# A change to a kernel

A Trainium2 kernel in raw Bass. Each change is traced through the code before it is run; then its result is given, and at the end why.

## The inputs

From the reference program:

~~~python
D_MODEL = 1024
BATCH = 1
SEQ = 256
DEPTH = 2
N_A = DEPTH // 2
N_B = DEPTH - N_A
N_META = 16
POOL_WINDOWS = (2, 4, 8, 16)
N_POOL_GROUPS = len(POOL_WINDOWS)
POOL_GROUP_DIM = D_MODEL // N_POOL_GROUPS
MAX_WINDOW = max(POOL_WINDOWS)
N_HEADS = 8
QK_NOPE_DIM = 128
QK_ROPE_DIM = 64
V_HEAD_DIM = 128
Q_LORA_RANK = 384
KV_LORA_RANK = 256
ROPE_THETA = 10000.0
ATTN_SCALE = (QK_NOPE_DIM + QK_ROPE_DIM) ** -0.5
Q_BLOCK = 128
N_EXPERT_GROUPS = 4
EXPERTS_PER_GROUP = 8
N_EXPERTS = N_EXPERT_GROUPS * EXPERTS_PER_GROUP
TOP_K_IN_GROUP = 2
D_EXPERT = 256
MOE_GROUP_ROWS = 256
RMS_EPS = 1e-6
NEG_INF = -1e30
D_FF = 2816
NORM_EPS = 1e-6
NSA_HEADS = 8
NSA_KV_HEADS = 2
NSA_GROUP = NSA_HEADS // NSA_KV_HEADS
NSA_HEAD_DIM = 64
CMP_BLOCK = 32
CMP_STRIDE = 16
SEL_BLOCK = 64
SEL_TOPK = 16
WINDOW = 512
FORCE_SCORE = 1e4
SSD_HEADS = 16
SSD_HEAD_DIM = 64
SSD_D_INNER = SSD_HEADS * SSD_HEAD_DIM
SSD_GROUPS = 2
SSD_STATE = 128
SSD_CONV = 4
SSD_CHUNK = 128
SSD_NORM_EPS = 1e-5
def setup_inputs(seed=0):
    out = dict(first_inputs(seed))
    for name, value in second_inputs(seed + 1).items():
        if name != "x":
            out[name + "_2"] = value
    return out
def setup_inputs(seed=0):
    import zlib
    import numpy as np
    out = dict(_drawn_inputs(seed))
    spreads = {}
    factors = {'b_q_norm': 3.362,
     'router_g_bias': 3.202,
     'a_cmp_pe_k_2': 191.128,
     'a_cmp_pe_v_2': 8.0,
     'c_w1_2': 8.0,
     'c_w2_2': 8.0,
     'c_ln_b_2': 5.739,
     'c_k_k_2': 7.438}
    for name, (base, spread) in spreads.items():
        noise = np.random.default_rng([zlib.crc32(name.encode()), seed]).standard_normal(out[name].shape)
        drawn = base * np.exp(spread * noise) if base else spread * noise
        out[name] = __import__('jax').numpy.asarray(drawn.astype(out[name].dtype))
    for name, factor in factors.items():
        out[name] = (out[name] * factor).astype(out[name].dtype)
    return out
~~~

## The kernel

This version passes the check below. Parts that the changes do not touch are left out, as marked.

~~~python
import math
from contextlib import ExitStack
import numpy as np
import concourse.bass as bass
from concourse import mybir
F32 = mybir.dt.float32
F32R = mybir.dt.float32r
ALU = mybir.AluOpType
ACT = mybir.ActivationFunctionType
AX = mybir.AxisListType.X
P = 128
D = 1024
KT = D // P
SEQ = 256
N_META = 16
L1 = SEQ + N_META
Q_TILES_1 = [(0, 128), (128, 128), (256, 16)]
NEG = -1e30
EPS = [1e-6, 1e-5, 64e-5, 4e-6]
# ... lines 20 to 30 left out
N_EXP = N_GROUPS * PER_GROUP
TURNS = N_EXP // 4
D_EXP = 256
# ... lines 34 to 38 left out
HD = 64
CMP_BLOCK = 32
# ... lines 41 to 58 left out
C_ID, C_ONE, C_CAUSAL, C_TRI, C_ROT, C_HEAD = 0, 128, 256, 384, 512, 640
# ... lines 60 to 112 left out
UNIT = 2048
# ... lines 114 to 147 left out
    gu = np.concatenate([g, u], axis=2)
# ... lines 149 to 153 left out
    gu = np.concatenate([g, u], axis=4)
    dn = np.asarray(down).reshape(TURNS, 4, D_EXP // P, P, 2, 512).transpose(0, 4, 2, 3, 1, 5)
# ... lines 156 to 164 left out
    first = [np.concatenate([i[f"a_cmp_w1_{kind}_2"][0].reshape(CMP_BLOCK, HD, HD).transpose(1, 0, 2).reshape(HD, -1)] * 2) for kind in "kv"]
# ... lines 166 to 226 left out
    for layer in range(2):
# ... lines 228 to 251 left out
        self.sem = nc.alloc_semaphore(name)
# ... lines 253 to 256 left out
    def at(self, n):
        return self.sem, self.base + n
    def one(self):
        self.given += 1
        return self.sem, 1
# ... lines 262 to 271 left out
        self.units, at = [], {}
# ... lines 273 to 286 left out
        self.slot, self.before, self.turn = [], [], []
# ... lines 288 to 302 left out
    def free(self, u, at):
        self.freed_by[u] = at
    def arrived(self, u):
        return self.loaded[self.slot[u]], 16 * self.turn[u]
    def buf(self, u):
        _, _, rows, n = self.units[u]
        if self.slot[u] < SLOTS:
            return self.W[0:rows, self.slot[u], 0:n]
        if self.slot[u] < SLOTS + EXTRA:
            return self.extra[0:rows, self.slot[u] - SLOTS, 0:n]
        return self.borrowed[self.slot[u] - SLOTS - EXTRA][0][0:rows, 0:n]
# ... lines 314 to 335 left out
        self.sq = nc.alloc_sbuf_tensor("sq", [P, KT, L1], F32)
        self.rs = nc.alloc_sbuf_tensor("rs", [P, 2, L1], F32)
# ... lines 338 to 340 left out
        self.ps = nc.alloc_psum_tensor("ps", [P, 8, 512], F32)
        self.small = nc.alloc_sbuf_tensor("small", [P, 8], F32)
        self.eps = nc.alloc_sbuf_tensor("eps", [P, len(EPS)], F32)
        self.dve_step, self.act_step = Signal(nc, "dve_step"), Signal(nc, "act_step")
    def sig(self, name):
        if name not in self.signals:
            self.signals[name] = self.spare.pop() if self.spare else Signal(self.nc, name)
        return self.signals[name].begin()
# ... lines 349 to 356 left out
    def con(self, at, n=P):
        return self.cst[:, at:at + n]
    def col(self, name, i=0, n=1):
        at = VEC_AT[name] + i
        return self.vec[:, at:at + n]
def link(eng, signal, instruction):
    instruction.then_inc(*signal.one())
    eng.wait_ge(*signal.now())
# ... lines 365 to 367 left out
        self.name, self.x, self.store, self.T, self.token_tiles, self.by, self.after, self.onto = name, x, store, T, tiles, by, after, onto
# ... lines 369 to 377 left out
        self.K, self.group = K, group
        self.loads = [(g, b) for g in group for b in range(len(g.loads))]
    def run(self, before, banks=8):
        K, nc, S = self.K, self.K.nc, self.K.stream
        made = K.sig("lin_made")
        stored = {"vector": K.sig("lin_stored_v"), "scalar": K.sig("lin_stored_s")}
        units = [S.take(g.name, b) for g, b in self.loads]
# ... lines 385 to 447 left out
def pool_mixer(K):
    nc, I, S = K.nc, K.ins, K.stream
    gt = KT // POOL_G
    band_unit, w_unit = S.take("pool_band"), S.take("pool_w")
    with ExitStack() as ctx:
# ... lines 453 to 465 left out
        eps_set, squared_a, squared_v, rooted, inverse = (K.sig(n) for n in ("eps_set", "squared", "squared_v", "rooted", "inverse"))
        scaled, mixed, stored_a, stored_v, made = (K.sig(n) for n in ("scaled", "mixed", "tile_stored_a", "tile_stored", "tile_made"))
# ... lines 468 to 513 left out
        def _(act):
            eps = K.eps[:, EPS.index(1e-6):EPS.index(1e-6) + 1]
# ... lines 516 to 553 left out
            def add(g):
                for m in range(g * gt, (g + 1) * gt):
                    dve.wait_ge(*made.at(m + 1))
                    nc.vector.scalar_tensor_tensor(out=K.h[:, m], in0=K.ps[:, m, 0:L1], scalar=K.col("a_scale", m),
                                                   in1=K.h[:, m], op0=ALU.mult, op1=ALU.add)
# ... lines 559 to 567 left out
def first_of(dve, K, mask, score, top):
    nc, n = K.nc, mask.shape[2]
    iota = K.con(C_IOTA + 8 - n, n).rearrange("p (a n) -> p a n", a=1).to_broadcast([P, 3, n])
    link(dve, K.dve_step, nc.vector.tensor_tensor(score, mask, iota, ALU.mult))
# ... lines 572 to 577 stand in the diff
        def sb(name, shape, dt=F32):
            return ctx.enter_context(nc.sbuf_tensor(f"{name}_{layer}", shape, dt))
        gate, pos = sb("gate", [P, 3, N_EXP]), sb("pos", [P, 3, N_EXP])
        count = sb("count", [1, 1], mybir.dt.int32)
        xh, xl, xr = sb("xh", [P, 2, D], F32R), sb("xl", [P, 2, D], F32R), sb("xr", [REST, D], F32R)
        small = sb("small", [P, 3, 64])
        S.extra = sb("w_extra", [P, EXTRA, UNIT])
        counted, placed, priced = K.sig("counted"), K.sig("pos_ready"), K.sig("gates_ready")
        x_taken, xl_made = K.sig("x_taken"), K.sig("xl_made")
        routing = route(K, layer, ctx, gain, small, gate, pos, count, (xh, xl, xr), counted, placed, priced, x_taken, xl_made)
        flat = lambda buf: buf[:].rearrange("p k t -> p (k t)")
        S.borrowed = [(flat(K.sq), routing["squares_read"])]
        gu_done, dn_done = K.sig("experts_gu_done"), K.sig("experts_dn_done")
        gu, dn = {}, {}
        for what, j in MOE_ORDER:
            u = S.take(f"moe_{what}_{layer}", j)
            if what == "gu":
                gu[j] = u
                S.free(u, gu_done.at(j + 1))
# ... lines 597 to 604 stand in the diff
            S.advance(sp)
        @block.tensor
        def _(pe):
# ... lines 608 to 614 stand in the diff
                in_slots["tensor"](pe)
        @block.scalar
        def _(act):
# ... lines 618 to 624 stand in the diff
                in_slots["scalar"](act)
        @block.vector
# ... lines 627 to 636 left out
        S.extra, S.borrowed = None, []
def route(K, layer, ctx, gain, small, gate, pos, count, x, counted, placed, priced, x_taken, xl_made):
    nc, S_ = K.nc, K.stream
    nr = N_GROUPS + N_EXP
    xh, xl, xr = x
# ... lines 642 to 645 left out
    bias = S_.buf(unit)[:, KT * 64:]
# ... lines 647 to 649 left out
    scaled, squared, summed, rooted = K.sig("scaled"), K.sig("squared"), K.sig("summed"), K.sig("rooted")
# ... lines 651 to 707 left out
        eps = EPS.index(1e-6)
# ... lines 709 to 723 left out
    def vector(dve, build_first):
# ... lines 725 to 727 left out
        S = lambda a, b: small[:, :, a:b]
# ... lines 729 to 765 left out
        def low(half):
# ... lines 767 to 790 left out
        do(v.tensor_tensor(S(24, 32), S(48, 56), S(62, 63).to_broadcast([P, 3, 8]), ALU.mult))
        do(v.tensor_tensor(S(32, 40), S(32, 40), S(24, 32), ALU.add))
# ... lines 793 to 799 stand in the diff
    def sb(name, shape, dt=F32):
        return ctx.enter_context(nc.sbuf_tensor(f"{name}_{layer}", shape, dt))
    sel, selr = sb("sel", [P, 2, 2, P], F32R), sb("sel_rest", [REST, 2, P], F32R)
    of_quad, gate_of = sb("slot_gates", [P, 4]), sb("slot_gate", [P, 2, 1])
    xg = sb("xg", [P, 2, KT, P])
    spread = sb("spread", [P, 2, L1], F32R)
    sil, hid = sb("slot_sil", [P, 2, D_EXP]), sb("slot_hid", [P, 2, D_EXP])
    hidT = sb("slot_hidT", [P, 2, ET, P])
    yt = sb("slot_y", [P, 2, D], F32R)
    s = lambda name: Signal(nc, f"slot_{name}_{layer}")
    sel_made, gate_ready, x_made, xg_a, xg_v = s("sel"), s("gated"), s("x_made"), s("xg_a"), s("xg_v")
    spread_made, spread_taken = s("spread"), s("spread_out")
# ... lines 812 to 839 stand in the diff
            for t, (t0, tn) in enumerate(Q_TILES_1):
                mm = nc.tensor.matmul(K.ps[:, 3, 288:292], onehot[t], gate[0:tn, t, 4 * i:4 * i + 4], start=t == 0, stop=t == 2)
            mm.then_inc(spread_made.sem, 1)
        def gate_up(i, ks):
            for k in ks:
                pe.wait_ge(*S.arrived(gu[KT * i + k]))
                w = S.buf(gu[KT * i + k])
                for j in range(4):
                    R = slice(j * CAP, (j + 1) * CAP)
                    mm = nc.tensor.matmul(K.ps[R, i % 2, :], xg[:, i % 2, k, R], w[:, j * 512:(j + 1) * 512],
                                          start=k == 0, stop=k == KT - 1, tile_position=(0, j * CAP))
# ... lines 851 to 857 stand in the diff
        def down(i):
# ... lines 859 to 872 left out
        def by_token(i, ms):
            pe.wait_ge(y_split.sem, 2 * i + 1 + ms[0] // 4)
            pe.wait_ge(spread_taken.sem, i + 1)
            for m in ms:
                if KT * i + m >= 2:
                    pe.wait_ge(added.sem, KT * i + m - 1)
# ... lines 879 to 923 stand in the diff
                nc.scalar.activation(sil[:, (i - 1) % 2], K.ps[:, (i - 1) % 2, 0:D_EXP], ACT.Silu).then_inc(silu_made.sem, 1)
                for half in range(2):
                    act.wait_ge(*dn_done.at(4 * i - 2 + 2 * half))
                    if i >= 2:
                        act.wait_ge(back.sem, KT * (i - 2) + 4 * half + 4)
# ... lines 929 to 940 stand in the diff
        column = lambda ap, tn: ap.rearrange("p (e a) -> p e a", a=1).to_broadcast([tn, 4, CAP])
        def choose(i):
            if i >= 2:
                dve.wait_ge(spread_made.sem, i - 1)
# ... lines 945 to 950 left out
            last.then_inc(sel_made.sem, 1)
        def price(i):
            dve.wait_ge(spread_taken.sem, i + 1)
            v.tensor_tensor(of_quad[:], of_quad[:], K.con(C_QUAD, 4), ALU.mult).then_inc(gate_ready.sem, 1)
            dve.wait_ge(gate_ready.sem, 2 * i + 1)
# ... lines 956 to 962 stand in the diff
            dve.wait_ge(y_taken.sem, 2 * i + 1 + half)
            v.tensor_tensor(yt[:, 1, at], K.ps[:, 4 + half], yt[:, 0, at], ALU.subtract).then_inc(y_split.sem, 1)
        if first:
# ... lines 966 to 972 stand in the diff
                dve.wait_ge(silu_made.sem, i)
                v.scalar_tensor_tensor(out=hid[:, (i - 1) % 2], in0=sil[:, (i - 1) % 2], scalar=gate_of[:, (i - 1) % 2],
                                       in1=K.ps[:, (i - 1) % 2, D_EXP:2 * D_EXP], op0=ALU.mult, op1=ALU.mult).then_inc(hid_made.sem, 1)
                dve.wait_ge(hid_turned.sem, i)
                v.tensor_copy(hidT[:, (i - 1) % 2], K.ps[:, 2, 0:ET * P].rearrange("p (m c) -> p m c", m=ET)).then_inc(hidT_made.sem, 1)
# ... lines 978 to 981 left out
            if i:
# ... lines 983 to 985 left out
                for m in range(KT):
                    if (i, m) == (TURNS, 4):
# ... lines 988 to 997 stand in the diff
        return ctx.enter_context(nc.sbuf_tensor(f"{name}_{layer}", shape, F32))
# ... lines 999 to 1001 left out
    hid, sil = [tiles[ET * j:ET * (j + 1)] for j in range(4)], tiles[4 * ET:5 * ET]
# ... lines 1003 to 1005 left out
    silu_made, gated = sg("silu_made"), sg("gated")
    gate_up_ready = lambda i, j: (gu_made.sem, 3 * i + j + 1) if j < 3 else gu_done.at(KT * (i + 1))
# ... lines 1008 to 1014 stand in the diff
            mm = nc.tensor.transpose(K.ps[0:N_EXP, 7, t0:t0 + tn], gate[0:tn, i], K.cst[0:tn, C_ID:C_ID + tn])
        mm.then_inc(turned.sem, 1)
        pe.wait_ge(copied.sem, 1)
        def gate_up(i, j):
# ... lines 1019 to 1034 left out
        for n, (i, half, j, m) in enumerate(downs):
# ... lines 1036 to 1041 left out
            for k in range(ET):
# ... lines 1043 to 1046 left out
                if n % 16 == 15:
                    mm.then_inc(dn_done.sem, 1)
            if n % 16 < 15:
                mm.then_inc(d_made.sem, 1)
    def scalar(act):
        for e in range(N_EXP):
            act.wait_ge(*gate_up_ready(*divmod(e, 4)))
# ... lines 1054 to 1060 stand in the diff
            last = nc.vector.tensor_tensor(K.xn[:, k], K.xn[:, k], K.ps[:, 6, 0:L1], ALU.mult)
        last.then_inc(copied.sem, 1)
        def hidden(e):
            dve.wait_ge(gate_spread.sem, e + 1)
            dve.wait_ge(*gate_up_ready(*divmod(e, 4)))
            for m in range(ET):
                dve.wait_ge(silu_made.sem, ET * e + m + 1)
                nc.vector.tensor_tensor(sil[m], sil[m], K.ps[:, 7, 0:L1], ALU.mult).then_inc(gated.sem, 1)
                dve.wait_ge(gated.sem, ET * e + m + 1)
                nc.vector.tensor_tensor(hid[e % 4][m], sil[m], K.ps[:, 2 + m, 0:L1], ALU.mult).then_inc(hid_made.sem, 1)
        for n, (i, half, j, m) in enumerate(downs):
# ... lines 1072 to 1106 left out
def project_heads(K, oT):
    nc, S = K.nc, K.stream
    parts, half_unit, n = 3, UNIT // 2, KT // 2
    with ExitStack() as ctx:
# ... lines 1111 to 1114 left out
        units = [S.take("b_w_o", u) for u in range(n)]
        x_high, x_split, w_high, w_split, made = K.sig("x_high"), K.sig("x_split"), K.sig("w_high"), K.sig("w_split"), K.sig("lin_made")
# ... lines 1117 to 1154 left out
            def remainder(u, j):
                dve.wait_ge(*w_high.at(2 * u + j + 1))
                nc.vector.tensor_tensor(wl[:, u % parts, halves[j]], S.buf(units[u])[:, halves[j]], wh[:, u % parts, halves[j]],
                                        ALU.subtract).then_inc(*w_split.one())
# ... lines 1159 to 1179 left out
    nc, S = K.nc, K.stream
    units = [("head", h) for h in range(4)] + [("tail", 0)] + [("head", h) for h in range(4, 8)] + [("tail", 1)]
# ... lines 1182 to 1197 left out
        rs = K.rs[:, 1]
# ... lines 1199 to 1201 left out
        hk_made, hq_made, sq_made, summed, rooted = K.sig("hk_made"), K.sig("hq_made"), K.sig("squared"), K.sig("summed"), K.sig("rooted")
# ... lines 1203 to 1227 left out
            def down(unit_pair, m, x, bank):
                u, at, wide = unit_pair[m // 2], m % 2 * P, (256, P)[m // 2]
                pe.wait_ge(*S.arrived(u))
                for k in range(KT):
                    if x is hk and m == 0:
                        pe.wait_ge(*hk_made.at(k + 1))
                    mm = nc.tensor.matmul(K.ps[:, bank, 0:L1], S.buf(u)[:, k * wide + at:k * wide + at + P], x[:, k], start=k == 0, stop=k == KT - 1)
                return mm
# ... lines 1236 to 1478 left out
    def __init__(self, K, gain, factor, rows_at=4):
        self.K, self.gain, self.grow, self.rows_at = K, gain, factor ** -2, rows_at
        K.posts += 1
        sig = lambda name: K.sig(f"post_{name}_{K.posts % 2}")
# ... lines 1483 to 1492 left out
        nc, K = self.K.nc, self.K
# ... lines 1494 to 1499 left out
    def scalar(self, act):
        nc, K = self.K.nc, self.K
        eps = EPS.index(self.grow * 1e-6)
        for t in range(2):
            act.wait_ge(*self.made.at(t + 1))
            link(act, K.act_step, nc.scalar.activation(self.junk[:, t].rearrange("p (b n) -> p b n", b=2), self.bank(t), ACT.Square, accum_out=self.ss[:, 0, t:t + 1]))
            nc.scalar.activation(self.ss[:, 1, t:t + 1], self.ss[:, 0, t:t + 1], ACT.Sqrt, bias=K.eps[:, eps:eps + 1],
                                 scale=self.grow / D).then_inc(*self.squared.one())
            act.wait_ge(*self.inverse.at(t + 1))
            nc.scalar.activation(self.y[:, t, 512:], self.bank(t)[:, 1], ACT.Copy, scale=self.ss[:, 2, t:t + 1]).then_inc(*self.scaled_a.one())
    def vector(self, dve):
        nc, K = self.K.nc, self.K
        for t in range(2):
            dve.wait_ge(*self.squared.at(t + 1))
            nc.vector.reciprocal(self.ss[:, 2, t:t + 1], self.ss[:, 1, t:t + 1]).then_inc(*self.inverse.one())
            dve.wait_ge(*self.inverse.at(t + 1))
            nc.vector.tensor_scalar(self.y[:, t, 0:512], self.bank(t)[:, 0], self.ss[:, 2, t:t + 1], None, ALU.mult).then_inc(*self.scaled_v.one())
    def update(self, dve, k):
        nc, K = self.K.nc, self.K
# ... lines 1519 to 1523 left out
        self.K, self.post, self.free_at = K, post, post.rows_at
# ... lines 1525 to 1528 left out
    def tensor(self, pe):
        self.post.turn(pe, 1)
    def scalar(self, act):
        pass
# ... lines 1533 to 1538 left out
    def vector(self, dve, k):
        self.post.update(dve, k)
class AfterExperts:
    def __init__(self, K):
        self.K, self.free_at = K, 0
        self.squared_a, self.squared_v, self.summed = K.sig("norm_squared"), K.sig("norm_squared_v"), K.sig("norm_summed")
        self.rooted, self.inverse, self.made = K.sig("norm_rooted"), K.sig("norm_inverse"), K.sig("x_made")
# ... lines 1546 to 1550 left out
    def tensor(self, pe):
        K, nc = self.K, self.K.nc
        for k in range(KT):
            pe.wait_ge(*(self.squared_a, self.squared_v)[k % 2].at(k // 2 + 1))
            mm = nc.tensor.matmul(K.ps[:, 7, 0:L1], K.con(C_ONE), K.sq[:, k], start=k == 0, stop=k == KT - 1)
        mm.then_inc(*self.summed.one())
    def scalar(self, act):
        K, nc = self.K, self.K.nc
        for k in range(0, KT, 2):
            nc.scalar.activation(K.sq[:, k], K.h[:, k], ACT.Square).then_inc(*self.squared_a.one())
        act.wait_ge(*self.summed.at(1))
        nc.scalar.activation(K.rs[:, 0], K.ps[:, 7, 0:L1], ACT.Sqrt, bias=K.eps[:, 0:1], scale=1.0 / D).then_inc(*self.rooted.one())
    def gpsimd(self, pool):
        K, nc = self.K, self.K.nc
# ... lines 1565 to 1570 left out
        K, nc = self.K, self.K.nc
# ... lines 1572 to 1575 left out
    def vector(self, dve, k):
        K, nc = self.K, self.K.nc
        nc.vector.scalar_tensor_tensor(out=K.xn[:, k, 0:SEQ], in0=K.h[:, k, N_META:], scalar=K.col("final_norm", k), in1=K.rs[:, 1, N_META:],
                                       op0=ALU.mult, op1=ALU.mult).then_inc(*self.made.one())
class NormAfterPost:
    def __init__(self, K, post, gain, X):
        self.K, self.post, self.gain, self.X = K, post, gain, X
        self.squared, self.summed, self.rooted = K.sig("norm_squared"), K.sig("norm_summed"), K.sig("norm_rooted")
        self.inverse, self.made = K.sig("norm_inverse"), K.sig("x_made")
    def total(self):
        return self.K.ps[:, self.post.rows_at, 0:SEQ]
    def tensor(self, pe):
        K, nc = self.K, self.K.nc
        self.post.turn(pe, 1)
        for k in range(KT):
            pe.wait_ge(*self.squared.at(k + 1))
            mm = nc.tensor.matmul(self.total(), K.con(C_ONE), self.X[:, k], start=k == 0, stop=k == KT - 1)
        mm.then_inc(*self.summed.one())
    def scalar(self, act):
        K, nc = self.K, self.K.nc
        for k in range(KT):
            act.wait_ge(*self.post.updated.at(k + 1))
            nc.scalar.activation(self.X[:, k], K.h[:, k, 0:SEQ], ACT.Square).then_inc(*self.squared.one())
        act.wait_ge(*self.summed.at(1))
        nc.scalar.activation(K.rs[:, 0, 0:SEQ], self.total(), ACT.Sqrt, bias=K.eps[:, 0:1], scale=1.0 / D).then_inc(*self.rooted.one())
    def root(self, dve):
        K, nc = self.K, self.K.nc
# ... lines 1603 to 1608 left out
        K, nc = self.K, self.K.nc
        nc.vector.scalar_tensor_tensor(out=self.X[:, k], in0=K.h[:, k, 0:SEQ], scalar=self.gain[:, k:k + 1], in1=K.rs[:, 1, 0:SEQ],
                                       op0=ALU.mult, op1=ALU.mult).then_inc(*self.made.one())
    def vector(self, dve):
        self.root(dve)
        for k in range(KT):
            self.make(dve, k)
def ffn(K, name, g_in, g_out, entry):
    nc, S = K.nc, K.stream
    n_down = FF_T // 2
    parts = 4
    half_unit = UNIT // 2
    gate_at, down_at = entry.free_at, 4 - entry.free_at
    with ExitStack() as ctx:
        def sb(label, shape, dt=F32):
            return ctx.enter_context(nc.sbuf_tensor(f"{label}_{K.next()}", shape, dt))
        high, low = sb("ffn_wh", [P, parts, UNIT], F32R), sb("ffn_wl", [P, parts, UNIT], F32R)
# ... lines 1626 to 1628 left out
        part_low, z = sb("ffn_part_low", [P, 2, SEQ]), sb("ffn_z", [P, 2, 2, SEQ])
        sil, hid = sb("ffn_sil", [P, 2, SEQ]), sb("ffn_hid", [P, 2, SEQ])
        sq = K.sq[:, :, 0:SEQ]
# ... lines 1632 to 1647 stand in the diff
        @block.sync
        def _(sp):
            S.advance(sp)
        @block.tensor
        def _(pe):
            tile = lambda a, k: slice((a * KT + k) * P, (a * KT + k + 1) * P)
            def by_high(b, s, a, k):
                return nc.tensor.matmul(pair_of(b)[:, a], high[:, s, tile(a, k)], X[:, k], start=k == 0, stop=False)
# ... lines 1656 to 1681 stand in the diff
                    first, final = u == 0 and k == 0, u == n_down - 1 and k == 1
                    tok = slice(t * P, (t + 1) * P)
                    for half in range(2):
                        w = slice(k * D + half * 512, k * D + (half + 1) * 512)
                        out = K.ps[:, down_at + 2 * t + half, :]
                        nc.tensor.matmul(out, hidh[:, f, tok], high[:, s, w], start=first, stop=False)
                        nc.tensor.matmul(out, hidh[:, f, tok], low[:, s, w], start=False, stop=False)
# ... lines 1689 to 1702 stand in the diff
                if n < last - 1:
                    for t in range(2):
                        mm = down(i, n % parts, t)
                    mm.then_inc(*unit_done.one())
                    continue
# ... lines 1708 to 1714 stand in the diff
            post.turn(pe, 0)
        @block.scalar
        def _(act):
            def round_unit(n, part=None):
                act.wait_ge(*S.arrived(units[n]))
                if n >= parts:
                    act.wait_ge(*unit_done.at(n - parts + 1))
                at = slice(0, UNIT) if part is None else slice(part * half_unit, (part + 1) * half_unit)
                nc.scalar.copy(high[:, n % parts, at], S.buf(units[n])[:, at]).then_inc(*w_high.one())
# ... lines 1724 to 1731 left out
                    round_unit(k // 3, (1, 0, 1)[k // 2])
            for j in range(2):
# ... lines 1734 to 1762 stand in the diff
                    pool.wait_ge(*summed.at(j))
                nc.gpsimd.tensor_tensor(sq[:, 0:w], sq[:, 0:w], sq[:, w:2 * w], ALU.add).then_inc(*summed.one())
            entry.gpsimd(pool)
        @block.vector
        def _(dve):
            def split_tokens(k):
                dve.wait_ge(*x_high.at(k + 1))
# ... lines 1770 to 1784 stand in the diff
                if b >= 8:
                    dve.wait_ge(*unit_done.at(order["dn", (b - 8) // 2] + 1))
                dve.wait_ge(*silu_made.at(b + 1))
                nc.vector.tensor_tensor(hid[:, b % 2], sil[:, b % 2], z[:, b % 2, 1], ALU.mult).then_inc(*product.one())
                dve.wait_ge(*product.at(b + 1))
                nc.vector.tensor_copy(hidh[:, b % 8], hid[:, b % 2]).then_inc(*hid_high.one())
                dve.wait_ge(*hid_high.at(b + 1))
                nc.vector.tensor_tensor(hidl[:, b % 8], hid[:, b % 2], hidh[:, b % 8], ALU.subtract).then_inc(*hid_made.one())
                dve.wait_ge(*hid_made.at(b + 1))
            entry.vector_first(dve)
            entry.vector(dve, 0)
            for k in range(KT):
# ... lines 1797 to 1808 stand in the diff
            post.vector(dve)
    return post
TT = [(0, P), (P, P)]
def nsa_ssd(K, post, gain, post_gain):
# ... lines 1813 to 1816 left out
    with ExitStack() as outer:
        joined = outer.enter_context(nc.sbuf_tensor("joined", [P, 2, 512 + SSD_INNER], F32))
        with ExitStack() as ctx:
# ... lines 1820 to 1825 left out
            with ExitStack() as inner:
                qkv = inner.enter_context(nc.sbuf_tensor("qkv", [P, 8, SEQ], F32))
                xbc = inner.enter_context(nc.sbuf_tensor("xbc", [P, XBC // P, SEQ], F32))
# ... lines 1829 to 1842 left out
def branches(K, X, qkv, tv, xbc, z, cv, rows, dta, acs, joined):
    nc, S = K.nc, K.stream
    scale = HD ** -0.5
    NT = XBC // P
# ... lines 1847 to 1850 left out
    half = CMP_STRIDE
    units = [(b, v, g) for b in range(2) for v in range(NSA_KV) for g in range(NSA_GROUP)]
# ... lines 1853 to 1870 left out
        misc, first = S.take("cmp_misc"), [S.take("cmp_w1", j) for j in range(2)]
# ... lines 1872 to 2160 left out
    nc, S = K.nc, K.stream
# ... lines 2162 to 2168 left out
        w_high, w_split, row_done = K.sig("w_high"), K.sig("w_split"), K.sig("unit_done")
        units = [S.take(name, u) for u in range(n // 2)]
# ... lines 2171 to 2185 left out
            def add(f, t, half):
                out, tok, w = K.ps[:, 4 + 2 * t + half, :], slice(t * P, (t + 1) * P), slice(half * 512, (half + 1) * 512)
                s = f % parts
                nc.tensor.matmul(out, fh[:, f, tok], wh[:, s, w], start=f == 0, stop=False)
                nc.tensor.matmul(out, fl[:, f, tok], wh[:, s, w], start=False, stop=False)
                return nc.tensor.matmul(out, fh[:, f, tok], wl[:, s, w], start=False, stop=f == n - 1)
# ... lines 2192 to 2225 left out
            def remainder(f):
                dve.wait_ge(*w_high.at(f + 1))
                nc.vector.tensor_tensor(wl[:, f % parts], rows(f), wh[:, f % parts], ALU.subtract).then_inc(*w_split.one())
# ... lines 2229 to 2244 left out
    units = [(c, g, q) for c in range(2) for g in range(SSD_GROUPS) for q in range(2)]
# ... lines 2246 to 2261 left out
        xd_made, gated, rooted = K.sig("x_ready"), K.sig("gated"), K.sig("rooted")
# ... lines 2263 to 2465 left out
def rwkv_factors(K, norm, r, k, sg, a, kk, ar, cl, low, mix_v, mix_r):
    nc, S = K.nc, K.stream
# ... lines 2468 to 2472 left out
    with ExitStack() as ctx:
        inv = ctx.enter_context(nc.sbuf_tensor("rw_inv", [P, 2, 2 * KT], F32))
        mixed = ctx.enter_context(nc.sbuf_tensor("rw_mix", [P, 3, KT, SEQ], F32))
# ... lines 2476 to 2478 left out
        raised, summed, rooted = K.sig("squared"), K.sig("summed"), K.sig("rooted")
        edge, shifted = K.sig("edge"), K.sig("shifted")
        inv_in, spread, cum, cexp = K.sig("inv_in"), K.sig("tile_made"), K.sig("exp_asked"), K.sig("exp_done")
        first, second = S.take("c_wa1"), S.take("c_wa2")
# ... lines 2483 to 2670 left out
    nc, S = K.nc, K.stream
# ... lines 2672 to 2810 left out
        S, Sd = (room2[:, j * KT * HD:(j + 1) * KT * HD].rearrange("p (f i) -> p f i", i=HD) for j in range(2))
# ... lines 2812 to 2891 left out
    nc, S = K.nc, K.stream
# ... lines 2893 to 2897 left out
        sq_in, sq_done, scaled = K.sig("exp_asked"), K.sig("exp_done"), K.sig("gated")
# ... lines 2899 to 2964 left out
    for layer in range(2):
# ... lines 2966 to 2972 left out
    K = Core(nc, ins)
# ... lines 2974 to 3000 left out
~~~

## The check

Each version is built for the chip and then run in the instruction-level simulator with its race detector on. The run must end, and the outputs must be finite and agree with the reference within bounds. A version can fail by a data race, a semaphore race, a deadlock, NaN or inf, wrong values, a read of memory that it has not written, or a refusal by the build. The simulator fills memory that was never written with NaN and refuses most reads of bytes that still belong to an earlier tile.

## Change 1, to the kernel above

~~~diff
--- before.py
+++ after.py
@@ -572,6 +572,7 @@
     link(dve, K.dve_step, nc.vector.reduce_max(top, score, AX))
     link(dve, K.dve_step, nc.vector.tensor_tensor(mask, score, top.to_broadcast([P, 3, n]), ALU.is_equal))
 REST = 32 + N_META
+QUARTER_BANKS = (2, 6, 3, 7)
 def moe(K, layer, gain):
     nc, S = K.nc, K.stream
     with ExitStack() as ctx:
@@ -597,8 +598,8 @@
             else:
                 dn[j] = u
                 S.free(u, dn_done.at(j + 1))
-        in_slots = experts_in_slots(K, layer, ctx, gate, pos, (xh, xl, xr), placed, x_taken, xl_made, gu, dn, gu_done, dn_done)
-        over_all = experts_over_all(K, layer, ctx, small, in_slots["room"], in_slots["first_taken"], gate, priced, gu, dn, gu_done, dn_done)
+        in_slots = experts_in_slots(K, layer, ctx, gate, pos, (xh, xl, xr), priced, x_taken, xl_made, gu, dn, gu_done, dn_done)
+        over_all = experts_over_all(K, layer, ctx, small, in_slots["room"], gate, priced, gu, dn, gu_done, dn_done)
         block = ctx.enter_context(nc.Block())
         @block.sync
         def _(sp):
@@ -608,7 +609,6 @@
             routing["tensor"](pe)
             pe.wait_ge(*counted.at(1))
             fullest = K.fullest(pe, count)
-            in_slots["tensor_first"](pe)
             with pe.If(fullest > CAP):
                 over_all["tensor"](pe)
             with pe.Else():
@@ -618,7 +618,6 @@
             routing["scalar"](act)
             act.wait_ge(*counted.at(1))
             fullest = K.fullest(act, count)
-            in_slots["scalar_first"](act)
             with act.If(fullest > CAP):
                 over_all["scalar"](act)
             with act.Else():
@@ -793,7 +792,7 @@
         v.tensor_tensor(groups(gate[:]), in_group(32), of_group, ALU.mult).then_inc(*priced.one())
         dve.wait_ge(*priced.now())
     return {"tensor": tensor, "scalar": scalar, "vector": vector, "squares_read": summed.at(1)}
-def experts_in_slots(K, layer, ctx, gate, pos, x, placed, x_taken, xl_made, gu, dn, gu_done, dn_done):
+def experts_in_slots(K, layer, ctx, gate, pos, x, priced, x_taken, xl_made, gu, dn, gu_done, dn_done):
     nc, S = K.nc, K.stream
     ET = D_EXP // P
     xh, xl, xr = x
@@ -812,28 +811,38 @@
     y_split = s("y_split")
     silu_made, hid_made, hid_turned, hidT_made = s("silu"), s("hid"), s("turn"), s("hidT")
     y_taken, back, added = s("y_out"), s("back"), s("added")
-    def tensor(pe, first=False):
+    def tensor(pe):
         def gather(i, halves):
             pe.wait_ge(sel_made.sem, i + 1)
             for half in halves:
-                if i == 0:
-                    pe.wait_ge(*x_taken.at(half + 1))
-                    pe.wait_ge(*xl_made.at(half + 1))
                 if half == 0 and i >= 2:
                     pe.wait_ge(hidT_made.sem, i - 1)
-                if half == 1 and i >= 1:
-                    pe.wait_ge(xg_v.sem, i)
                 if half == 1 and i >= 2:
-                    pe.wait_ge(spread_taken.sem, i - 1)
+                    pe.wait_ge(xg_v.sem, i - 1)
+                if half == 1:
+                    pe.wait_ge(spread_taken.sem, max(i - 1, 1))
                 for k in range(4):
-                    f, to = (4 * half + k) * P, K.ps[:, 2 + half, k * P:(k + 1) * P]
-                    for t in range(2):
-                        nc.tensor.matmul(to, xh[:, t, f:f + P], sel[:, i % 2, t], start=t == 0, stop=False)
-                        nc.tensor.matmul(to, xl[:, t, f:f + P], sel[:, i % 2, t], start=False, stop=False)
-                    mm = nc.tensor.matmul(to, xr[:, f:f + P], selr[:, i % 2], start=False, stop=True)
+                    mm = gather_slice(i, 4 * half + k, K.ps[:, 2 + half, k * P:(k + 1) * P])
                 mm.then_inc(x_made.sem, 1)
+        def gather_slice(i, k, to):
+            f = k * P
+            for t in range(2):
+                nc.tensor.matmul(to, xh[:, t, f:f + P], sel[:, i % 2, t], start=t == 0, stop=False)
+                nc.tensor.matmul(to, xl[:, t, f:f + P], sel[:, i % 2, t], start=False, stop=False)
+            return nc.tensor.matmul(to, xr[:, f:f + P], selr[:, i % 2], start=False, stop=True)
+        def gather_first(q):
+            pe.wait_ge(sel_made.sem, 1)
+            pe.wait_ge(*x_taken.at(q // 2 + 1))
+            pe.wait_ge(*xl_made.at(q // 2 + 1))
+            for k in range(2):
+                mm = gather_slice(0, 2 * q + k, K.ps[:, QUARTER_BANKS[q], k * P:(k + 1) * P])
+            mm.then_inc(x_made.sem, 1)
         def turn_gates(i):
-            pe.wait_ge(xg_v.sem, min(i + 2, TURNS))
+            if i:
+                pe.wait_ge(xg_v.sem, min(i + 1, TURNS - 1))
+            else:
+                pe.wait_ge(*priced.at(1))
+                pe.wait_ge(xg_a.sem, 3)
             onehot = [(sel[:, i % 2, t] if t < 2 else selr[0:N_META, i % 2]).bitcast(F32) for t in range(3)]
             for t, (t0, tn) in enumerate(Q_TILES_1):
                 nc.tensor.transpose(K.ps[:, 3, t0:t0 + tn], onehot[t], K.cst[0:tn, C_ID:C_ID + tn])
@@ -851,7 +860,7 @@
                 mm.then_inc(gu_done.sem, 1)
         def turn_hidden(i):
             pe.wait_ge(hid_made.sem, i + 1)
-            pe.wait_ge(xg_a.sem, min(i + 2, TURNS))
+            pe.wait_ge(xg_a.sem, 4 + min(i + 1, TURNS - 1))
             for m in range(ET):
                 mm = nc.tensor.transpose(K.ps[:, 2, m * P:(m + 1) * P], hid[:, i % 2, m * P:(m + 1) * P], K.con(C_ID))
             mm.then_inc(hid_turned.sem, 1)
@@ -879,45 +888,55 @@
                 to, f = K.ps[:, 6 + m % 2, 0:L1], slice(m * P, (m + 1) * P)
                 nc.tensor.matmul(to, yt[:, 0, f], spread[:, i % 2], start=True, stop=False)
                 nc.tensor.matmul(to, yt[:, 1, f], spread[:, i % 2], start=False, stop=True).then_inc(back.sem, 1)
-        if first:
-            gather(0, (0,))
-            return
-        for i in range(TURNS):
-            pe.wait_ge(xg_a.sem, i + 1)
-            if i:
-                pe.wait_ge(xg_v.sem, i + 1)
+        gather_first(0)
+        for q in range(4):
+            if q < 3:
+                gather_first(q + 1)
+            else:
+                turn_gates(0)
+            pe.wait_ge(xg_a.sem, q + 1)
+            gate_up(0, (2 * q, 2 * q + 1))
+        gather(1, (0, 1))
+        turn_hidden(0)
+        for i in range(1, TURNS):
+            pe.wait_ge(xg_a.sem, 4 + i)
+            pe.wait_ge(xg_v.sem, i)
             gate_up(i, (0, 1))
-            if i:
+            if i > 1:
                 turn_hidden(i - 1)
             gate_up(i, (2, 3))
-            if i:
-                down(i - 1)
-            else:
-                gather(0, (1,))
-            if i + 1 < TURNS:
-                gather(i + 1, (0,))
-            if i == 0:
-                pe.wait_ge(xg_v.sem, 1)
+            down(i - 1)
+            if i == TURNS - 1:
+                turn_gates(i)
+                by_token(i - 1, range(0, 4))
+                by_token(i - 1, range(4, KT))
+                gate_up(i, (4, 5, 6, 7))
+                continue
+            gather(i + 1, (0,))
             gate_up(i, (4, 5))
-            if i + 1 < TURNS:
-                gather(i + 1, (1,))
+            gather(i + 1, (1,))
             gate_up(i, (6,))
             turn_gates(i)
-            if i:
-                by_token(i - 1, range(0, 4))
+            by_token(i - 1, range(0, 4))
             gate_up(i, (7,))
-            if i:
-                by_token(i - 1, range(4, KT))
+            by_token(i - 1, range(4, KT))
         turn_hidden(TURNS - 1)
         down(TURNS - 1)
         by_token(TURNS - 1, range(4, KT))
-    def scalar(act, first=False):
+    def scalar(act):
         def take_x(i):
-            act.wait_ge(x_made.sem, 2 * i + 1)
+            act.wait_ge(x_made.sem, 2 * i + 3)
             nc.scalar.copy(xg[:, i % 2, 0:4], K.ps[:, 2].rearrange("p (k s) -> p k s", k=4)).then_inc(xg_a.sem, 1)
-        if first:
-            take_x(0)
-            return
+        def take_spread(i):
+            act.wait_ge(spread_made.sem, i + 1)
+            if i >= 2:
+                act.wait_ge(gate_ready.sem, 2 * i)
+            nc.scalar.copy(of_quad[:], K.ps[:, 3, 288:292])
+            nc.scalar.copy(spread[:, i % 2], K.ps[:, 3, 0:L1]).then_inc(spread_taken.sem, 1)
+        for q in range(4):
+            act.wait_ge(x_made.sem, q + 1)
+            nc.scalar.copy(xg[:, 0, 2 * q:2 * q + 2], K.ps[:, QUARTER_BANKS[q], 0:2 * P].rearrange("p (k s) -> p k s", k=2)).then_inc(xg_a.sem, 1)
+        take_spread(0)
         for i in range(TURNS + 1):
             if i:
                 act.wait_ge(*gu_done.at(KT * i))
@@ -929,12 +948,8 @@
                     nc.scalar.copy(yt[:, 0, half * 512:(half + 1) * 512], K.ps[:, 4 + half]).then_inc(y_taken.sem, 1)
             if i + 1 < TURNS:
                 take_x(i + 1)
-            if i < TURNS:
-                act.wait_ge(spread_made.sem, i + 1)
-                if i >= 2:
-                    act.wait_ge(gate_ready.sem, 2 * i)
-                nc.scalar.copy(of_quad[:], K.ps[:, 3, 288:292])
-                nc.scalar.copy(spread[:, i % 2], K.ps[:, 3, 0:L1]).then_inc(spread_taken.sem, 1)
+            if 0 < i < TURNS:
+                take_spread(i)
     def vector(dve, first=0):
         v = nc.vector
         slots = lambda ap: ap.rearrange("p (e c) -> p e c", c=CAP)
@@ -956,7 +971,7 @@
             v.reduce_sum(gate_of[:, i % 2], of_quad[:], AX).then_inc(gate_ready.sem, 1)
             dve.wait_ge(gate_ready.sem, 2 * i + 2)
         def take_x(i):
-            dve.wait_ge(x_made.sem, 2 * i + 2)
+            dve.wait_ge(x_made.sem, 2 * i + 4)
             v.tensor_copy(xg[:, i % 2, 4:8], K.ps[:, 3].rearrange("p (k s) -> p k s", k=4)).then_inc(xg_v.sem, 1)
         def split_y(i, half):
             at = slice(half * 512, (half + 1) * 512)
@@ -966,7 +981,6 @@
             choose(0)
             return
         choose(1)
-        take_x(0)
         for i in range(TURNS + 1):
             if i:
                 price(i - 1)
@@ -988,10 +1002,9 @@
                         split_y(i - 1, 1)
                     dve.wait_ge(back.sem, KT * (i - 1) + m + 1)
                     v.tensor_tensor(K.h[:, m], K.h[:, m], K.ps[:, 6 + m % 2, 0:L1], ALU.add).then_inc(added.sem, 1)
-    return {"tensor": tensor, "scalar": scalar, "vector": vector, "tensor_first": lambda pe: tensor(pe, True),
-            "scalar_first": lambda act: scalar(act, True), "vector_first": lambda dve, i: vector(dve, 1),
-            "room": (xg, sil, hid, hidT), "first_taken": xg_a}
-def experts_over_all(K, layer, ctx, small, room, first_taken, gate, priced, gu, dn, gu_done, dn_done):
+    return {"tensor": tensor, "scalar": scalar, "vector": vector, "vector_first": lambda dve, i: vector(dve, 1),
+            "room": (xg, sil, hid, hidT)}
+def experts_over_all(K, layer, ctx, small, room, gate, priced, gu, dn, gu_done, dn_done):
     nc, S = K.nc, K.stream
     ET = D_EXP // P
     def sb(name, shape):
@@ -1008,7 +1021,6 @@
     downs = [(i, half, j, m) for i in range(TURNS) for half in range(2) for j in range(4) for m in range(4)]
     def tensor(pe):
         pe.wait_ge(*priced.at(1))
-        pe.wait_ge(first_taken.sem, 1)
         for i, (t0, tn) in enumerate(Q_TILES_1):
             nc.tensor.matmul(K.ps[:, 6, t0:t0 + tn], small[0:tn, i, 21:22].to_broadcast([tn, P]), K.cst[0:tn, C_ID:C_ID + tn], start=True, stop=True)
         for i, (t0, tn) in enumerate(Q_TILES_1):
@@ -1054,7 +1066,6 @@
             for m in range(ET):
                 nc.scalar.activation(sil[m], K.ps[:, m, 0:L1], ACT.Silu).then_inc(silu_made.sem, 1)
     def vector(dve):
-        dve.wait_ge(first_taken.sem, 1)
         dve.wait_ge(turned.sem, 1)
         nc.vector.tensor_copy(gT[:], K.ps[0:N_EXP, 7, 0:L1])
         for k in range(KT):
@@ -1632,16 +1643,15 @@
         rs = K.rs[:, 1, 0:SEQ]
         x_high, x_split, squared, summed = K.sig("x_high"), K.sig("x_split"), K.sig("squared"), K.sig("squares_added")
         totalled, rooted = K.sig("summed"), K.sig("rooted")
-        w_high, w_split, first_split, unit_done = K.sig("w_high"), K.sig("w_split"), K.sig("first_split"), K.sig("unit_done")
+        w_high, w_split, unit_done = K.sig("w_high"), K.sig("w_split"), K.sig("unit_done")
         low_copied, added, scaled, silu_made, product, hid_high, hid_made = (
             K.sig(s) for s in ("low_copied", "halves_added", "pair_scaled", "silu_made", "product", "hid_high", "hid_made"))
         post = PostNorm(K, g_out, 0.5, down_at)
         order = {what: n for n, what in enumerate(FF_ORDER)}
         last = len(FF_ORDER) - 1
         units = [S.take(f"{name}_{what}", i) for what, i in FF_ORDER]
-        S.free(units[0], first_split.at(2))
-        for n, u in enumerate(units[1:], 1):
-            S.free(u, w_split.at(n))
+        for n, u in enumerate(units):
+            S.free(u, w_split.at(n + 1))
         pair_of = lambda b: K.ps[:, gate_at + 2 * (b % 2):gate_at + 2 * (b % 2) + 2]
         total = K.ps[:, down_at + 3, 0:SEQ]
         block = ctx.enter_context(nc.Block())
@@ -1656,26 +1666,31 @@
             def by_low(b, s, a, k):
                 return nc.tensor.matmul(pair_of(b)[:, a, 0:SEQ], low[:, s, tile(a, k)], XH[:, k], start=False, stop=k == KT - 1)
             def gate_up_first():
-                for k0 in range(0, KT, 4):
+                for b in range(2):
+                    for k0 in range(0, KT, 4):
+                        for a in range(2):
+                            pe.wait_ge(*w_high.at(2 * b + a + 1))
+                            for k in range(k0, k0 + 4):
+                                if b == 0:
+                                    pe.wait_ge(*x_split.at(k + 1))
+                                by_high(b, b, a, k)
+                for b in range(2):
+                    pe.wait_ge(*w_split.at(b + 1))
                     for a in range(2):
-                        pe.wait_ge(*w_high.at(a + 1))
-                        for k in range(k0, k0 + 4):
-                            pe.wait_ge(*x_split.at(k + 1))
-                            by_high(0, 0, a, k)
-                for a in range(2):
-                    pe.wait_ge(*first_split.at(a + 1))
-                    for k in range(KT):
-                        mm = by_low(0, 0, a, k)
-                return mm
+                        for k in range(KT):
+                            mm = by_low(b, b, a, k)
+                    mm.then_inc(*unit_done.one())
             def gate_up(b, n):
-                if b >= 2:
-                    pe.wait_ge(*added.at(b - 1))
-                pe.wait_ge(*w_split.at(n))
+                pe.wait_ge(*added.at(b - 1))
+                pe.wait_ge(*w_split.at(n + 1))
                 for a in range(2):
                     for k in range(KT):
                         by_high(b, n % parts, a, k)
                         mm = by_low(b, n % parts, a, k)
-                return mm
+                    if n == 2 and a == 0:
+                        pe.wait_ge(*summed.at(3))
+                        nc.tensor.matmul(total, K.con(C_ONE), sq[:, 0], start=True, stop=True).then_inc(*totalled.one())
+                mm.then_inc(*unit_done.one())
             def down(u, s, t):
                 for k in range(2):
                     f = (2 * u + k) % 8
@@ -1689,14 +1704,14 @@
                         mm = nc.tensor.matmul(out, hidl[:, f, tok], high[:, s, w], start=False, stop=final)
                 return mm
             entry.tensor(pe)
+            gate_up_first()
             for n, (what, i) in enumerate(FF_ORDER[0:last]):
+                if n < 2:
+                    continue
                 if what == "gu":
-                    (gate_up(i, n) if n else gate_up_first()).then_inc(*unit_done.one())
-                    if n == 1:
-                        pe.wait_ge(*summed.at(3))
-                        nc.tensor.matmul(total, K.con(C_ONE), sq[:, 0], start=True, stop=True).then_inc(*totalled.one())
+                    gate_up(i, n)
                     continue
-                pe.wait_ge(*w_split.at(n))
+                pe.wait_ge(*w_split.at(n + 1))
                 pe.wait_ge(*hid_made.at(2 * i + 2))
                 if i == 0:
                     pe.wait_ge(*rooted.at(1))
@@ -1708,7 +1723,7 @@
                 for t in range(2):
                     down(i, n % parts, t)
                     if t == 0:
-                        pe.wait_ge(*w_split.at(last))
+                        pe.wait_ge(*w_split.at(last + 1))
                         pe.wait_ge(*hid_made.at(2 * i + 4))
                     down(i + 1, last % parts, t).then_inc(*post.made.one())
             pe.wait_ge(*added.at(FF_T))
@@ -1734,29 +1749,36 @@
                 for k in range(4 * j, 4 * j + 4):
                     last_square = nc.scalar.activation(sq[:, k], entry.src(k), ACT.Square)
                 last_square.then_inc(*squared.one())
+            def copy_low(b):
+                act.wait_ge(*unit_done.at(order["gu", b] + 1))
+                if b:
+                    act.wait_ge(*added.at(b))
+                nc.scalar.copy(part_low[:], pair_of(b)[:, :, SEQ:]).then_inc(*low_copied.one())
+            def silu(b):
+                act.wait_ge(*scaled.at(b + 1))
+                nc.scalar.activation(sil[:, b % 2], z[:, b % 2, 0], ACT.Silu).then_inc(*silu_made.one())
             round_unit(2)
+            copy_low(0)
+            round_unit(3)
+            copy_low(1)
+            round_unit(4)
+            act.wait_ge(*totalled.at(1))
+            nc.scalar.activation(K.rs[:, 0, 0:SEQ], total, ACT.Sqrt, bias=K.eps[:, 0:1], scale=1.0 / D).then_inc(*rooted.one())
+            silu(0)
+            silu(1)
             for n, (what, i) in enumerate(FF_ORDER):
+                if n < 2:
+                    continue
                 if what == "gu":
-                    act.wait_ge(*unit_done.at(n + 1))
-                    if i:
-                        act.wait_ge(*added.at(i))
-                    nc.scalar.copy(part_low[:], pair_of(i)[:, :, SEQ:]).then_inc(*low_copied.one())
+                    copy_low(i)
                 if n + 3 <= last:
                     round_unit(n + 3)
                 if what == "gu":
-                    if i == 0:
-                        act.wait_ge(*totalled.at(1))
-                        nc.scalar.activation(K.rs[:, 0, 0:SEQ], total, ACT.Sqrt, bias=K.eps[:, 0:1], scale=1.0 / D).then_inc(*rooted.one())
-                    act.wait_ge(*scaled.at(i + 1))
-                    nc.scalar.activation(sil[:, i % 2], z[:, i % 2, 0], ACT.Silu).then_inc(*silu_made.one())
+                    silu(i)
             entry.settled(act)
             post.scalar(act)
         @block.gpsimd
         def _(pool):
-            for part in range(2):
-                pool.wait_ge(*w_high.at(part + 1))
-                at = slice(part * half_unit, (part + 1) * half_unit)
-                nc.gpsimd.tensor_tensor(low[:, 0, at], S.buf(units[0])[:, at], high[:, 0, at], ALU.subtract).then_inc(*first_split.one())
             pool.wait_ge(*squared.at(2))
             for j, w in enumerate((4, 2, 1)):
                 if j:
@@ -1770,15 +1792,13 @@
                 nc.vector.scalar_tensor_tensor(out=XL[:, k], in0=entry.src(k), scalar=g_in[:, k:k + 1], in1=XH[:, k],
                                                op0=ALU.mult, op1=ALU.subtract).then_inc(*x_split.one())
             def remainder(n):
-                dve.wait_ge(*w_high.at(n + 3))
+                dve.wait_ge(*w_high.at(n + 3 if n else 2))
                 s = n % parts
                 nc.vector.tensor_tensor(low[:, s], S.buf(units[n]), high[:, s], ALU.subtract).then_inc(*w_split.one())
-            def scale(b):
+            def add(b):
                 dve.wait_ge(*low_copied.at(b + 1))
                 nc.vector.tensor_tensor(z[:, b % 2], pair_of(b)[:, :, 0:SEQ], part_low[:], ALU.add).then_inc(*added.one())
-                if b == 0:
-                    dve.wait_ge(*rooted.at(1))
-                    link(dve, K.dve_step, nc.vector.reciprocal(rs, K.rs[:, 0, 0:SEQ]))
+            def scale(b):
                 dve.wait_ge(*added.at(b + 1))
                 nc.vector.tensor_tensor(z[:, b % 2], z[:, b % 2], K.rs[:, 1:2, 0:SEQ].to_broadcast([P, 2, SEQ]), ALU.mult).then_inc(*scaled.one())
             def times(b):
@@ -1797,12 +1817,26 @@
                 if k + 1 < KT:
                     entry.vector(dve, k + 1)
                 split_tokens(k)
+            remainder(0)
             remainder(1)
             remainder(2)
+            add(0)
+            remainder(3)
+            add(1)
+            dve.wait_ge(*rooted.at(1))
+            link(dve, K.dve_step, nc.vector.reciprocal(rs, K.rs[:, 0, 0:SEQ]))
+            scale(0)
+            scale(1)
+            remainder(4)
+            times(0)
+            times(1)
             for n, (what, i) in enumerate(FF_ORDER):
+                if n < 2:
+                    continue
                 if what == "gu":
+                    add(i)
                     scale(i)
-                if 1 <= n <= last - 2:
+                if 3 <= n <= last - 2:
                     remainder(n + 2)
                 if what == "gu":
                     times(i)
~~~

### Trace

1. Hunks in order.
 - `QUARTER_BANKS = (2, 6, 3, 7)` is added.
 - `moe` passes `priced` for `placed`. It drops `first_taken`, `tensor_first` and `scalar_first`.
 - In `experts_in_slots`, turn 0's gather becomes four quarters in banks 2, 6, 3, 7. All are taken by ACT, with four `xg_a` increments and no `xg_v`.
 - The waits on `x_made`, `xg_a`, `xg_v` and `spread_taken` are renumbered. The PE loop is reordered, and the last turn differs.
 - `experts_over_all` loses its `first_taken` waits.
 - In `ffn`, `first_split` goes, unit 0's remainder moves to DVE, and all `w_split` numbers rise by one. `gate_up_first` does units 0 and 1. `copy_low`, `silu` and `add` are split out, and the total matmul moves inside unit 2.

2. Turn 0 counts. `gather_first(q)` increments `x_made` once, so it reaches 4. ACT waits `x_made` q+1, copies 2 chunks into `xg[:, 0, 2q:2q+2]` and increments `xg_a`. PE waits `xg_a` q+1 and runs `gate_up(0, (2q, 2q+1))`. The chunks match. Turn 1's halves then bring `x_made` to 5 and 6: ACT's `2 * i + 3` gives 5, DVE's `2 * i + 4` gives 6. For i=7 these are 17 and 18, and the total is 4+14=18. `xg_a` ends at 4+7=11, and `xg_v` at 7. `turn_hidden(7)` asks 4+min(8,7)=11, and `turn_gates(7)` asks min(8,7)=7. All are reachable.

3. Bank 2. Quarter 0 is read by ACT before `xg_a` 1, and PE has waited for 4 before `gather(1, (0, 1))` overwrites it. `turn_hidden(0)` waits `xg_a` 5, so take_x(1) has emptied the bank. `gather(2, (0,))` waits `hidT_made` 1. A middle trip, i=4: `gather(5, (0,))` waits `hidT_made` 4, after the transpose of turn 3, the latest one issued. Bank 2 is clean.

4. Bank 3. `gather_first(2)` writes it. `turn_gates(0)` waits `xg_a` 3, the copy of that quarter. `gather(1)` half 1 waits `spread_taken` max(0,1)=1. `gather(2)` half 1 waits `xg_v` 1, and `turn_gates(1)` waits `xg_v` 2. `gather(3)` half 1 waits `spread_taken` 2 and `xg_v` 2. In the last turn, does `turn_gates(7)` overwrite `turn_gates(6)` while ACT still reads? No gather stands between and there is no direct wait. But `turn_hidden(6)` precedes it on PE and waits `hid_made` 7. That product uses `gate_of` from `price(6)`, which waits `spread_taken` 7. The chain orders it.

5. Banks 6 and 7. Quarters 1 and 3 are read by ACT before `xg_a` 2 and 4. The first `by_token(0)` comes in turn 1, past `xg_a` 5. What of earlier readers in routing? `gather_first(1)` writes bank 6 after `x_taken.at(1)` and `xl_made.at(1)`; bank 7 comes after count 2 of each. Routing's own bank assignment is left out, so no fault can be shown here; the old code likewise tied bank 2 to half 0 and bank 3 to half 1.

6. Data before first read. `gather_slice` reads `xh`, `xl`, `xr` columns `k * P`. Quarters 0 and 1 cover columns 0–511, 2 and 3 the rest, against waits of `q // 2 + 1`. `sel_made` 1 covers `sel[:, 0]`. `turn_gates(0)` reads `gate`, now before any `xg_v`; `pe.wait_ge(*priced.at(1))` covers the write, whose last instruction carries that increment. The name `placed` disappears from the function. No printed line there uses it, and `choose`'s middle lines are left out.

7. Reuse of `of_quad` and `spread`. `take_spread(1)` has no `gate_ready` wait, yet it overwrites `of_quad`, which `price(0)` reads. ACT reaches it in trip i=1 after `dn_done.at(4)`. `down(0)` needs the turned hidden values, hence `price(0)`. `spread[:, 1]` is rewritten for turn 7 after `spread_made` 8; that matmul follows `by_token(5)` on PE, and MATMULs complete in program order (the Trainium skill's TensorE page). In turn 7 `by_token(6)` reads `spread[:, 0]`, which no later turn writes.

8. Progress in the slots. DVE runs `choose(1)` before the loop, so `gather(1)` has `sel_made` 2. Its half 1 needs `spread_taken` 1, which ACT gives right after the quarters. `turn_gates(0)` on PE stands before the wait for `xg_a` 4, and needs only `xg_a` 3. ACT's fourth quarter copy needs `x_made` 4, issued earlier. `turn_hidden(0)` needs silu of turn 0: `gu_done` 8, complete by then. In the last turn `by_token(6)` needs the y copies of `down(6)`, already issued; nothing there needs `gate_up(7, (4, ...))`. No cycle appears.

9. The overflow branch. The early gather that used bank 2 and `xg` is gone, so the lost `first_taken` waits guarded only removed accesses. `priced` still gates PE, and DVE follows `turned`.

10. `ffn` rounding. The printed call `round_unit(k // 3, (1, 0, 1)[k // 2])` fits units 0 and 1 rounded in halves: `w_high` 1 to 4. Unit 2 gives 5. `gate_up_first` waits `2 * b + a + 1`, 1 to 4, and `tile(a, k)` lies in half a. `remainder(0)` waits 2, `remainder(1)` waits 4, `remainder(2)` waits 5, `remainder(3)` 6, `remainder(4)` 7: these match. The loop then gives 5 up to `last`, so `w_split` reaches `last + 1`, the value waited on at the end. `S.free(u, w_split.at(n + 1))` follows both readers, since the remainder waited for the rounding.

11. Slot reuse and pairs. `round_unit(4)` waits `unit_done` 1, fired after `by_low` of unit 0, so `high[:, 0]` is free; `remainder(4)` inherits that for `low[:, 0]`. Pair 0 and pair 1 lie in four separate banks, one accumulation group per bank; `by_high` starts at k=0 and `by_low` stops at k=7. `gate_up(2, 2)` waits `added` 1, and ACT's read of pair 0 precedes that add through `low_copied`. `part_low` has one buffer: `copy_low(1)` waits `added` 1, `copy_low(2)` waits 2.

12. Cycle in `ffn`? ACT: round 2, low 0, round 3, low 1, round 4, then `totalled`. DVE: remainders 0, 1, 2, add 0, remainder 3, add 1, then `rooted`. PE inside unit 2 needs `w_split` 3, `added` 1 and `summed` 3; the last comes from gpsimd on ACT's squares, already issued. So `totalled`, `rooted`, scales, `silu` and products follow. The contents of `FF_ORDER` are left out; entry 2 must be a gate-up unit for `n == 2` to fire. Entries 0 and 1 were already so, and nothing printed contradicts it.

13. Remaining `ffn` hazards. `total` sits in a down bank; the first `down` still waits `rooted`. `add(2)` writes `z[:, 0]` after `times(0)`, which waited `silu_made` 1 and `product`. `scale` waits `added` before reading its input, and `link` settles `rs`. Operand shapes and engines are as before.

14. Weighing. No printed line shows a fault. The riskiest new access is quarter 1's write to bank 6 while routing may still be emptying x; `x_taken` and `xl_made` close it as far as printed. After that come the unseen use of `placed` and `FF_ORDER`'s third entry. The forecast is a pass.

Verdict before the run: it passes the check (chance of passing: 80 in 100).

### Result

The version passed the check. It also gave the right result on a Trainium2 chip.

## Why change 1 passed

A near version failed with a data race:

~~~text
RaceCondition: Single-core race (core 0)
READ(gate_0) without proper synchronization with prior op WRITE(gate_0) which is DVE instruction #83, but this READ is only synchronized with DVE instructions through #74.
Prior Instruction I-4686 : DVE TensorTensor wait:S[dve_step]>=32 out=[dt.float32@gate_0_set:[[96, 128], [1, 96]]] in=[dt.float32@small_0_set+32:[[192, 128], [64, 3], [0, 4], [1, 8]], dt.float32@small_0_set+12:[[192, 128], [64, 3], [1, 4], [0, 8]]] op=AluOpType.mult  update:S[eps_set]++1
[cut]
~~~

From that version to this one:

~~~diff
--- before.py
+++ after.py
@@ -599,5 +599,5 @@
                 dn[j] = u
                 S.free(u, dn_done.at(j + 1))
-        in_slots = experts_in_slots(K, layer, ctx, gate, pos, (xh, xl, xr), placed, x_taken, xl_made, gu, dn, gu_done, dn_done)
+        in_slots = experts_in_slots(K, layer, ctx, gate, pos, (xh, xl, xr), priced, x_taken, xl_made, gu, dn, gu_done, dn_done)
         over_all = experts_over_all(K, layer, ctx, small, in_slots["room"], gate, priced, gu, dn, gu_done, dn_done)
         block = ctx.enter_context(nc.Block())
@@ -793,5 +793,5 @@
         dve.wait_ge(*priced.now())
     return {"tensor": tensor, "scalar": scalar, "vector": vector, "squares_read": summed.at(1)}
-def experts_in_slots(K, layer, ctx, gate, pos, x, placed, x_taken, xl_made, gu, dn, gu_done, dn_done):
+def experts_in_slots(K, layer, ctx, gate, pos, x, priced, x_taken, xl_made, gu, dn, gu_done, dn_done):
     nc, S = K.nc, K.stream
     ET = D_EXP // P
@@ -821,5 +821,5 @@
                     pe.wait_ge(xg_v.sem, i - 1)
                 if half == 1:
-                    pe.wait_ge(spread_taken.sem, i)
+                    pe.wait_ge(spread_taken.sem, max(i - 1, 1))
                 for k in range(4):
                     mm = gather_slice(i, 4 * half + k, K.ps[:, 2 + half, k * P:(k + 1) * P])
@@ -842,4 +842,5 @@
                 pe.wait_ge(xg_v.sem, min(i + 1, TURNS - 1))
             else:
+                pe.wait_ge(*priced.at(1))
                 pe.wait_ge(xg_a.sem, 3)
             onehot = [(sel[:, i % 2, t] if t < 2 else selr[0:N_META, i % 2]).bitcast(F32) for t in range(3)]
~~~

The read most at risk is in `turn_gates(0)`: PE uses `gate[0:tn, t, 4 * i:4 * i + 4]` as a matmul operand. Before the change its wait on `xg_v` also covered `gate`, because DVE's `take_x(0)` ran after routing had ended with `dve.wait_ge(*priced.now())`. Now ACT takes all four quarters, so `xg_a` 3 says nothing of DVE's pricing. `sel_made` is no substitute: `choose(0)` belongs to `vector_first`, likely run before pricing. The line that holds is `pe.wait_ge(*priced.at(1))`, whose increment sits on the write itself.

The near version lacked that line, and its message names the write: DVE #83, a TensorTensor multiply into all 96 columns of `gate_0`, while the READ was synchronized only through DVE #74. The operands fit `v.tensor_tensor(groups(gate[:]), in_group(32), of_group, ALU.mult).then_inc(*priced.one())`. The printed update is on `eps_set`, likely the same semaphore reused through `self.spare.pop()`. The message does not print the reading instruction, but the only differing line that adds an order is that wait before the `turn_gates(0)` matmul. The other changed wait, on `spread_taken`, asked for more in the near version: `gather(2, (1,))` waited for count 2, which only the later `turn_gates(1)` makes possible. That is a second fault, a deadlock, and not the one reported.

The deciding rule comes from the code and the message, and agrees with the Trainium skill's page "Trainium Architecture — The Big Picture": engines run in parallel and are ordered only by semaphores. This version also gave the right result on the chip. The near version on a chip: not run.

The trace in hindsight. Step 6 decided it: it saw that `gate` is now read before any `xg_v` and closed the read with `pe.wait_ge(*priced.at(1))`.

Step 8 is false in saying `turn_gates(0)` "needs only `xg_a` 3". It also waits for `priced` 1, as step 6 had said. Progress still holds, since DVE's pricing needs nothing from the quarters in the printed lines.

Step 13 is false in saying that in `ffn` "Operand shapes and engines are as before": as step 1 had said, unit 0's remainder moves to DVE, and it is now one whole unit where gpsimd did two halves. No hazard follows, since `remainder(0)` waits for `w_high` 2.

Step 14 ranks quarter 1's write to bank 6 as riskiest; the near version's race was on `gate`.

Steps 5, 6 and 12 rested on left-out lines: routing's banks, the body of `choose` and `FF_ORDER`. The pass settles for this build that no use of `placed` broke it and that no race on bank 6 was reported.

To carry over. When a copy moves to another engine and a consumer's wait moves with it, list every buffer that the old wait covered through the old engine's program order, and find what still orders the consumer after each such producer, as the wait on `priced` does here.
